# A change to a kernel

A Trainium2 kernel in raw Bass. Each change is traced through the code before it is run; then its result is given, and at the end why.

## The inputs

From the reference program:

~~~python
D_MODEL = 1024
BATCH = 1
SEQ = 512
DEPTH = 2
CTX_LEN = 256
GRID_W = 64
EPS = 1e-6
ROPE_BASE = 10000.0
Q_BLOCK = 128
f32 = jnp.float32
H_A = 4
DH_A = 64
DV_A = 2 * DH_A
A_W = H_A * DV_A
H_B = 4
DH_B = 128
B_W = H_B * DH_B
GDN_CHUNK = 64
CONV_K = 5
H_C = 8
DH_C = 128
WIN_R = 8
WIN_C = 16
MIX_ODD = H_C * DH_C
MIX_EVEN = A_W + B_W
EVEN_IN = 3 * A_W + 4 * B_W + 4 * H_B
EVEN_CUTS = [A_W, 2 * A_W, 3 * A_W, 3 * A_W + 3 * B_W, 3 * A_W + 4 * B_W]
FF_HIDDEN = ((8 * D_MODEL // 3 + 255) // 256) * 256
N_EVEN = (DEPTH + 1) // 2
N_ODD = DEPTH // 2
N_MIXERS = 3
PLE_DIM = 256
D_FF = 4 * D_MODEL
RMS_EPS = 1e-6
SC_WIDTH = 3
ATTN_HEAD_DIM = 128
ATTN_HEADS_PER_GROUP = D_MODEL // ATTN_HEAD_DIM
DILATED_PATTERNS = ((128, 1), (512, 4), (2048, 16))
N_ATTN_GROUPS = len(DILATED_PATTERNS)
ROPE_THETA = 500000.0
ROPE_DIM = ATTN_HEAD_DIM // 4
D_RNN = 1280
N_LRU_BLOCKS = 10
LRU_BLOCK = D_RNN // N_LRU_BLOCKS
LRU_CONV_WIDTH = 4
LRU_C = 8.0
_drawn_inputs = setup_inputs
def setup_inputs(seed=0):
    out = dict(first_inputs(seed))
    for name, value in second_inputs(seed + 1).items():
        if name != "x":
            out[name + "_2"] = value
    return out
def setup_inputs(seed=0):
    import zlib
    import numpy as np
    out = dict(_drawn_inputs(seed))
    spreads = {}
    factors = {'norm_mix': 7.424,
     'norm_ffn': 4.554,
     'diff_qk_gain': 8.0,
     'diff_lambda': 8.0,
     'diff_subln': 52.936,
     'gdn_norm': 8.0,
     'na_qk_gain': 8.0,
     'na_rpb': 64.0,
     'norm_ple_2': 200.0,
     'norm_mix_2': 7.492,
     'norm_mlp_2': 33.485,
     'p_2': 8.0,
     'attn_w_qkv_2': 3.185,
     'attn_w_o_2': 3.198,
     'ple_w_gate_2': 8.0,
     'ple_w_proj_2': 8.0}
    for name, (base, spread) in spreads.items():
        noise = np.random.default_rng([zlib.crc32(name.encode()), seed]).standard_normal(out[name].shape)
        drawn = base * np.exp(spread * noise) if base else spread * noise
        out[name] = __import__('jax').numpy.asarray(drawn.astype(out[name].dtype))
    for name, factor in factors.items():
        out[name] = (out[name] * factor).astype(out[name].dtype)
    return out
~~~

## The kernel

This version passes the check below. Parts that the changes do not touch are left out, as marked.

~~~python
from contextlib import ExitStack
import numpy as np
import concourse.bass as bass
from concourse import mybir
P = 128
D = 1024
KD = D // P
LAT, CTX = 512, 256
T = LAT + CTX
NT = T // P
HD = 128
FF = 2816
# ... lines 13 to 38 left out
def shape_constants():
    c = {}
    p = np.arange(P)
    c["ident"] = np.eye(P)
# ... lines 43 to 84 left out
    for name, width in parts:
# ... lines 86 to 88 left out
CONST_PARTS = [("ident", P), ("ones", P), ("sel", 2), ("sel16", 16), ("half", P), ("rotA", P), ("upto", 2 * P),
# ... lines 90 to 129 left out
def views(nc, ctx):
# ... lines 131 to 139 left out
    psl = ctx.enter_context(nc.psum_tensor("ps_lin", [P, 2, 1024], F32))
    psc = ctx.enter_context(nc.psum_tensor("ps_c", [P, 1024], F32))
# ... lines 142 to 213 left out
    m["PROD"] = [psc[:, LAT:1024], psl[:, 1, LAT:1024], psl[:, 0, 0:LAT], psl[:, 0, LAT:1024], psl[:, 1, 0:LAT],
# ... lines 215 to 226 left out
    for name, width in (("down0", T), ("down1", LAT)):
# ... lines 228 to 256 left out
LATE = ("mix2", "mlp2", "ple2", "mix3", "mlp3", "ple3")
# ... lines 258 to 275 left out
    def loop(self, count, per, body, first=0):
# ... lines 277 to 284 left out
def network(nc, a):
    with ExitStack() as ctx:
        m = views(nc, ctx)
        s = Sems(nc, ctx)
        X, H, O, psl, psc, psd = (m[k] for k in ("X", "H", "O", "psl", "psc", "psd"))
        ident, ones, WC, WR = m["ident"], m["ones"], m["WC"], m["WR"]
# ... lines 291 to 296 left out
        DECAY0 = [whole(psl[:, d, :]) for d in range(2)]
# ... lines 298 to 305 left out
        def made(n, i, first=False):
# ... lines 307 to 309 left out
        def _(sp):
# ... lines 311 to 401 left out
            def strassen_fills(name, prev, fill):
                _, base, ev, half = STRASSEN[name]
# ... lines 404 to 414 left out
            def strassen_done(name):
                _, base, ev, half = STRASSEN[name]
# ... lines 417 to 426 left out
            def down_phase(name, w, free, then=None):
                _, base, _, groups = DOWN[name]
# ... lines 429 to 441 left out
            def down_over(name):
                _, base, _, groups = DOWN[name]
                sp.wait_ge(s.u_m, 7 * (base + 4 * len(groups)))
            def down_done(name):
                _, base, _, groups = DOWN[name]
# ... lines 447 to 490 left out
                for k in range(2):
                    load(m["WP"][k], v[:, k, :, :], s.ple_in)
            def ple_phase(l, then=None):
                w, base = a["ple_w_gate_2"][l], STRASSEN[f"ple{l}"][1]
                for sl in range(2):
                    down_done(f"mdown{l}")(sl)
                    fill_cols(w, sl, sl * 256)
                if then is not None:
                    then()
                for sl in range(2):
                    sp.wait_ge(s.u_m, 7 * (base + sl) + 3)
                    fill_cols(w, sl, 512 + sl * 256)
            def positions():
                down_over("mdown0")
                sp.dma_start(m["DT"][:, 0, :].bitcast(I32), a["pos"]).then_inc(s.pos_in, 16)
                load(m["band"], a["band"], s.band_in)
            mlp_up_phase(0, "sc_out")
            down_phase("mdown0", a["mlp_w_down_2"][0], strassen_done("mup0"), lambda: ple_load(0))
            ple_phase(0, positions)
            w = a["attn_w_qkv_2"]
            b = BUFS["dil"]
            def dil_head(h, first):
                _, base, _, _ = STRASSEN["dil"]
                v = w.rearrange("(k p) n -> p k n", p=P)
                for g in range(4):
                    if first and g < 2:
                        strassen_done("ple0")(g)
                    else:
                        sp.wait_ge(s.u_m, 7 * (base + 4 * h + g - 2) + 4)
                    fill_pair(w, g % 2, [g * D + h * P, (3 + g) * D + h * P] if g < 3 else
                              [7 * D + h * P, 8 * D + h * P])
                    if g == 1:
                        if first:
                            sp.wait_ge(s.u_m, 7 * base)
                        else:
                            for q in range(2):
                                sp.wait_ge(buf_full[q], b + h)
                        for j in range(2):
                            load(m["WV0"][:, 4 * j:4 * j + 4, :], v[:, 4 * j:4 * j + 4, ds(6 * D + h * P, P)], s.v0_in)
            dil_head(0, True)
            with sp.Fori(1, 8) as h:
                dil_head(h, False)
            def last_slots_done(sl):
                sp.wait_ge(s.u_m, 7 * (STRASSEN["dil"][1] + 30 + sl) + 4)
            cols_phase("dil_out", a["attn_w_o_2"], 2, first_free=last_slots_done)
            mlp_up_phase(1, "dil_out")
            down_phase("mdown1", a["mlp_w_down_2"][1], strassen_done("mup1"), lambda: ple_load(1))
            ple_phase(1)
            for k in range(KD):
                sp.wait_ge(s.h_new, H_COUNT["final"] - KD + k + 1)
                sp.dma_start(a["out"][:, k, :], H[:, k, 0:LAT]).then_inc(s.stored, 16)
            sp.wait_ge(s.stored, 16 * KD)
        @block.tensor
        def _(pe):
            mm = pe.matmul
            def steps(out, pairs):
# ... lines 547 to 552 stand in the diff
                for j, (lhs, rhs) in enumerate(pairs):
                    if norm_of in LATE and j == KD - 1:
                        square_sum(norm_of, width)
                    if norm_of:
                        pe.wait_ge(s.h_new, H_COUNT[norm_of] - KD + j + 1)
                    if conv:
                        pe.wait_ge(s.o_conv, j + 1)
                    if between is not None and j == len(pairs) // 2:
                        between()
                    for u, v in parts(width):
                        last = mm(psl[:, par, u:v], lhs, rhs[:, u:v], start=(j == 0),
                                  stop=(j == len(pairs) - 1))
                last.then_inc(buf_full[par], 1)
            def begun(name, n, k0, k1, width):
                if k0 == 0:
                    pe.wait_ge(ring_full[0], 32 * (FILLS[name] + 1))
                    pe.wait_ge(buf_free[n], BUFS[name])
                for k in range(k0, k1):
                    for u, v in parts(width):
                        last = mm(psl[:, n, u:v], WC[0][:, k, n * P:(n + 1) * P], O[:, k, u:v], start=(k == 0),
                                  stop=(k == KD - 1))
                if k1 == KD:
                    last.then_inc(buf_full[n], 1)
            def cols_phase(name, iters, width, src=H, norm_of=None, conv=False, ahead=0):
                f, b = FILLS[name], BUFS[name]
                def two(i, first):
                    for sl in range(2):
                        pe.wait_ge(ring_full[sl], 32 * (f + i + 1))
                        for n in range(2):
                            head = first and sl == n == 0
                            if first and sl == 0 and n < ahead:
                                begun(name, n, KD - 1, KD, width)
                                continue
                            product(n, b + 2 * i + sl, [(WC[sl][:, k, n * P:(n + 1) * P], src[:, k, :])
                                                        for k in range(KD)], width,
                                    norm_of=norm_of if head else None, conv=conv and head)
                two(0, True)
                with pe.Fori(1, iters) as i:
                    two(i, False)
            def down_phase(name, over=True):
                st, base, ev, groups = DOWN[name]
                src, width, (_, weights, _), sums = m["DOWN"][name]
                hw, f, G = width // 2, FILLS[name], len(groups)
                prod = [v[:, 0:hw] for v in m["PROD"]]
                shared = sum_order(name, [p for p in range(len(sums)) if p not in HERE[name]])
                local = sum_order(name, HERE[name])
                sums_first = range(G - 1) if st < 2 else ()
                there = sum(5 * (len(m["DOWN"][x][3]) - len(HERE[x])) for x in list(DOWN)[:st])
                here = sum(5 * len(HERE[x]) for x in list(DOWN)[:st])
                for q in range(4 * G):
                    sl, c, g = q % 2, q // G, q % G
                    n, e, np_ = base + q, ev + c, groups[g]
                    raw, ws = WC[sl], weights[sl]
                    def four(i, lhs, rhs, order=None):
                        for j in range(np_):
                            p = 4 * g + j
# ... lines 609 to 622 left out
                    if q and q not in sums_first:
                        raw_products()
                    pe.wait_ge(s.u_ws, n + 1)
                    if g == 0:
                        pe.wait_ge(s.u_free, 3 * e - 1)
                    four(5, ws["sum"][:, :, 0:P], lambda p: src[:, 2 * p + 1, hw:width])
                    four(2, ws["sum"][:, :, P:2 * P], lambda p: src[:, 2 * p, 0:hw])
                    if q in sums_first:
                        if g == 0:
                            pe.wait_ge(s.u_out, 2 * e)
                        four(6, ws["21-11"], lambda p: sums[p][4], 0)
                        four(7, ws["12-22"], lambda p: sums[p][3], 1)
                        four(1, ws["11+22"], lambda p: sums[p][2], 2)
                        raw_products()
                        continue
                    if q == 0:
                        raw_products()
                    if g == 0:
                        pe.wait_ge(s.u_free, 3 * e)
                    four(1, ws["11+22"], lambda p: sums[p][2], 2)
                    if g == 0:
                        pe.wait_ge(s.u_out, 2 * e)
                    four(7, ws["12-22"], lambda p: sums[p][3], 1)
                    four(6, ws["21-11"], lambda p: sums[p][4], 0)
                if over:
                    pe.wait_ge(s.u_out, 2 * (ev + 4))
            def strassen(name, width, of, over=True, between=None, own=None):
                inputs_first = of not in LATE
                st, base, ev, half = STRASSEN[name]
                sums, weights, _ = m["STR"][name]
                hw, f = width // 2, FILLS[name]
                m1, m2, m3, m4, m5, m6, m7 = (v[:, 0:hw] for v in m["PROD"])
                b12_22, b21_11, b11_22, b21_22, b11_12 = sums
                B11, B22 = H[:, 0:KD:2, 0:hw], H[:, 1:KD:2, hw:width]
                for q in range(2):
                    pe.wait_ge(buf_free[q], BUFS[name])
                def slot(i, sl):
                    n, e = base + 2 * i + sl, ev + 2 * i + sl
                    raw, ws = WC[sl], weights[sl]
                    first, reused = isinstance(i, int) and i == sl == 0, not isinstance(n, int) or n > 0
                    def four(out, lhs, rhs, ready):
                        for j in range(4):
                            if first and ready is None:
                                pe.wait_ge(s.h_new, H_COUNT[of] - KD + 2 * j + 2)
                            elif first:
                                pe.wait_ge(s.u_bs, 20 * st + ready(j))
                            last = mm(out, lhs[:, j, :], rhs[:, j, :], start=(j == 0), stop=(j == 3))
                        last.then_inc(s.u_m, 1)
                    def raw_products():
                        if reused:
                            pe.wait_ge(s.u_copy, 2 * e)
                        four(m3, raw[:, 0:KD:2, 0:P], b12_22, lambda j: 2 * j + 1)
                        four(m4, raw[:, 1:KD:2, P:2 * P], b21_11, lambda j: 2 * j + 2)
                    pe.wait_ge(ring_full[sl], 32 * (f + i + 1))
                    if not (first and inputs_first):
                        raw_products()
# ... lines 679 to 684 stand in the diff
                        raw_products()
                    if first and own is not None:
                        pe.wait_ge(s.ple_out, own + 2)
                    if first and not inputs_first:
                        square_sum(of, width)
                    if reused:
                        pe.wait_ge(s.u_free, 3 * e)
                    four(m1, ws["11+22"], b11_22, lambda j: 8 + 3 * j + 1)
                    if reused:
                        pe.wait_ge(s.u_out, 2 * e)
                    four(m7, ws["12-22"], b21_22, lambda j: 8 + 3 * j + 2)
                    if between is not None:
                        between(4 * i + 2 * sl)
                    four(m6, ws["21-11"], b11_12, lambda j: 8 + 3 * j + 3)
                    if between is not None:
                        between(4 * i + 2 * sl + 1)
                for sl in range(2):
                    slot(0, sl)
                if between is not None:
                    for sl in range(2):
                        slot(1, sl)
                else:
                    with pe.Fori(1, half) as i:
                        for sl in range(2):
                            slot(i, sl)
                if over:
                    pe.wait_ge(s.u_out, 2 * (ev + 2 * half))
                else:
                    pe.wait_ge(s.u_copy, 2 * (ev + 2 * half))
                    pe.wait_ge(s.u_free, 3 * (ev + 2 * half) - 1)
            def norm(name, width):
                for k in range(KD):
                    pe.wait_ge(s.n_sq, k + 1)
                    for u, v in parts(width):
                        last = mm(psc[:, u:v], ones, m["SQ"][:, k % 2, u:v], start=(k == 0), stop=(k == KD - 1))
                    last.then_inc(s.n_mm, 1)
            def square_sum(name, width):
                pe.wait_ge(s.n_acc, ACC_COUNT[name])
                for u, v in parts(width):
                    mm(psc[:, u:v], ones, m["RS"][:, 1, u:v], start=True, stop=False)
                pe.wait_ge(s.n_sq, H_COUNT[name])
                for u, v in parts(width):
                    last = mm(psc[:, u:v], ones, m["SQ"][:, 1, u:v], start=False, stop=True)
                last.then_inc(s.n_mm, 1)
            def wait_h(name):
                pe.wait_ge(s.h_new, H_COUNT[name])
            pe.wait_ge(s.const_in, 16)
            def modulate(out, weights):
                for k in range(KD):
                    j = k % 4
                    last = mm(out[32 * j:32 * j + 32, :], m["SC"][:, k, :], weights[:, k, :], start=(k < 4), stop=(k >= 4))
                last.then_inc(s.mod_mm, 1)
            def gather(out, rows, n):
                for c in range(n):
                    last = mm(out[:, 2 * c:2 * c + 2], rows[:, c * P:(c + 1) * P], m["sel"], start=True, stop=True)
                last.then_inc(s.mod_sum, 1)
            norm("mix0", T)
            pe.wait_ge(s.cc_ready, 2)
            for n in range(5):
                if n < 4:
                    pe.wait_ge(mod_in[n], 16)
                    if n >= 2:
                        pe.wait_ge(s.mod_out, n - 1)
                    modulate(psl[:, n % 2, 0:LAT], m["W0"][:, n, :].rearrange("p (k n) -> p k n", k=KD))
# ... lines 749 to 758 stand in the diff
                        if norm_of and t == 0:
                            pe.wait_ge(s.h_new, H_COUNT[norm_of] - KD + k + 1)
                        last = mm(psl[:, t % 2, 0:width], H[:, k, t * P:(t + 1) * P], weights[:, k, :],
                                  start=(k == 0), stop=(k == KD - 1))
                    last.then_inc(buf_full[t % 2], 1)
                    if t == 0 and behind_first is not None:
                        behind_first()
            pe.wait_ge(s.wg_in, 16)
            for u, v in parts(T):
                for k in range(KD):
                    j = k % 4
                    last = mm(psd[32 * j:32 * j + 32, u:v], m["WG"][:, k, :], H[:, k, u:v], start=(k < 4), stop=(k >= 4))
            last.then_inc(s.g_raw, 1)
            def gates():
                pe.wait_ge(s.g_act, 1)
                for t in range(NT):
                    last = mm(psd[:, t * 16:(t + 1) * 16], m["GR"][:, t * P:(t + 1) * P], m["sel16"], start=True, stop=True)
                last.then_inc(s.g_raw, 1)
            values(BUFS["even_v"], m["WV"], FILLS["even_v"], behind_first=gates)
            pe.wait_ge(s.const_rest, 16)
            pe.wait_ge(s.g_ready, 4)
            for d in range(2):
                last = mm(psd[:, 512 + d * 24:512 + d * 24 + 24].rearrange("p (t h) -> p t h", t=NT),
                          m["upto"][:, d, :], m["e_la"][:, :, 4 * d:4 * d + 4], start=True, stop=True)
            last.then_inc(s.g_raw, 1)
            for q in range(2):
                pe.wait_ge(buf_free[q], BUFS["even_b"])
            pe.wait_ge(s.g_ready, 6)
            PR, PT = m["PR"], m["PT"]
            fb, bb = FILLS["even_b"], BUFS["even_b"]
            def later(h, sl, n, between=None):
                pe.wait_ge(ring_full[sl], 32 * (fb + h + 1))
                product(n, bb + 2 * h + sl, [(WC[sl][:, k, n * P:(n + 1) * P], H[:, k, :]) for k in range(KD)], T,
                        between=between)
            def mod_slot(h, j):
                if j == 1:
                    pe.wait_ge(s.mod_new, h)
                if j:
                    pe.wait_ge(s.mod_out, 4 + MOD_STEPS * h + j)
                    gather(psd[:, 8 * (j - 1):8 * j], m["AT"], 4)
                if j < MOD_STEPS:
                    pe.wait_ge(s.mod_full, 16 * (MOD_STEPS * h + j + 1))
                    modulate(psd[:, LAT:2 * LAT], m["WX"])
            with pe.Fori(0, H_EVEN) as h:
                for j, ps in enumerate([psc, psl[:, 1, :]]):
                    pe.wait_ge(s.d_sq, 2 * h + j + 1)
                    if j:
                        pe.wait_ge(buf_free[1], bb + 2 * h)
                    for u, v in parts(T):
                        last = mm(ps[:, u:v], m["half"], m["SQ"][:, j, u:v], start=True, stop=True)
                    last.then_inc(s.d_ms, 1)
                later(h, 0, 0)
                mod_slot(h, 0)
                for j, (q, ps) in enumerate([("QN", psc[:, 0:LAT]), ("KN", psc[:, LAT:2 * LAT])]):
                    pe.wait_ge(s.d_norm, 2 * h + j + 1)
                    mm(ps, m["rotA"], m[q][:, 0:LAT], start=True, stop=True).then_inc(s.d_rot, 1)
# ... lines 815 to 881 left out
            def delta_head(h):
# ... lines 883 to 897 left out
                for t in range(NT):
                    last = pe.transpose(psl[:, 0, t * P:(t + 1) * P], gv[:, t * P:(t + 1) * P], ident)
# ... lines 900 to 902 left out
                for t in range(NT):
                    last = pe.transpose(psl[:, 1, t * P:(t + 1) * P], gk[:, t * P:(t + 1) * P], ident)
# ... lines 905 to 954 left out
                                  start=True, stop=True)
                    last.then_inc(s.r_ycy, 1)
                for e in range(1, LEVELS):
                    if e == LAST:
                        for d in range(2):
                            last_products(d)
                        for d in range(2):
                            last_updates(d)
                        continue
                    for g in range(3):
                        masked_products(e, g)
                    for g in range(3):
                        updates(e, g)
                    if n is not None and e == 2:
                        pe.wait_ge(s.r_kq_out, 2 * h + 2)
                        delta_sums(n, 0, SIDE)
                    if n is not None and e == 3:
                        pe.wait_ge(s.r_ln, 2 * n + 1)
                        delta_sums(n, 1, SIDE)
                    if n is not None and e == 4:
                        pe.wait_ge(s.r_ln, 2 * n + 2)
                        delta_decay(n, 0, SIDE)
                    if n is not None and e == 5:
                        pe.wait_ge(s.r_qe, 2 * n + 1)
                        delta_decay(n, 1, SIDE)
                for d in range(2):
                    pe.wait_ge(s.r_ops, OPS_STEPS * h + 4 + d)
                    pe.wait_ge(s.r_y, R_Y * (h + 1) + d - 1)
                    for t in range(NT):
                        j = d * NT + t
                        last = mm(psl[:, d, t * P:(t + 1) * P], m["nwT"][:, j, :], gY[:, j, :], start=True, stop=True)
                    last.then_inc(s.r_w, 1)
                pe.wait_ge(s.r_ops, OPS_STEPS * (h + 1))
                pe.wait_ge(s.r_aqk, 2 * h + 2)
                for i in range(NT):
                    n = 12 * h + 2 * i
                    for d in range(2):
                        j = d * NT + TILES[d][i]
                        at = slice(d * 512, d * 512 + P)
                        if i == 0:
                            pe.wait_ge(s.r_w_out, 2 * h + d + 1)
                        else:
                            pe.wait_ge(s.r_state, n + d - 1)
                        last = mm(psc[:, at], gY[:, j, :], m["bv"][:, j, :], start=True, stop=(i == 0))
                        if i:
                            last = mm(psc[:, at], m["nwT"][:, j, :], m["gst"][:, d, :], start=False, stop=True)
                        last.then_inc(s.r_u, 1)
                    for d in range(2):
                        j = d * NT + TILES[d][i]
                        at = slice(d * 512, d * 512 + P)
                        pe.wait_ge(s.r_u_out, n + d + 1)
                        if i:
                            pe.wait_ge(s.r_o, n + d - 1)
                            mm(psl[:, d, 512:512 + P], m["gst"][:, d, :], qg[:, j, :], start=True, stop=False)
                        mm(psl[:, d, 512:512 + P], m["gu"][:, d, :], m["aqk"][:, j, :], start=(i == 0), stop=True)\
# ... lines 1010 to 1019 stand in the diff
            pe.wait_ge(s.r_state, 12 * H_EVEN)
            pe.wait_ge(s.r_o, 12 * H_EVEN)
            pe.wait_ge(s.o_new, 2 * H_EVEN - 1)
            begun("even_out", 0, 0, 2, T)
            delta_out_sums(H_EVEN - 1, whole(psc))
            begun("even_out", 0, 2, KD - 1, T)
            pe.wait_ge(s.o_new, 2 * H_EVEN)
            cols_phase("even_out", 2, T, O, ahead=1)
            square_sum("ffn0", T)
# ... lines 1029 to 1034 stand in the diff
            values(BUFS["odd_v"] + 3, m["WV1"], width=2 * P)
            NPT, SB = m["NPT"], m["SB"]
            def raw_q(h, out):
                pe.wait_ge(ring_full[h % 2], 32 * (FILLS["near_qk"] + h // 2 + 1))
                steps(out, [(WC[h % 2][:, k, 0:P], H[:, k, 0:LAT]) for k in range(KD)]).then_inc(s.a_lin, 1)
            def raw_k(h, k0, k1):
                for k in range(k0, k1):
                    for u, v in parts(T):
                        last = mm(psd[:, u:v], WC[h % 2][:, k, P:2 * P], H[:, k, u:v], start=(k == 0), stop=(k == KD - 1))
                if k1 == KD:
                    last.then_inc(s.a_lin, 1)
            def late_values(h, t0, t1):
                if t0 == 0:
                    pe.wait_ge(s.v1_in, 64)
                    pe.wait_ge(s.a_ln, 2 * H_ODD)
                    pe.wait_ge(s.a_raw, H_ODD + h + 2)
                c = (h - (H_ODD - 2)) * P
                for t in range(t0, t1):
                    last = steps(psd[:, t * P:(t + 1) * P],
                                 [(H[:, k, t * P:(t + 1) * P], WC[0][:, k, c:c + P]) for k in range(KD)])
                last.then_inc(s.a_lin, 1)
            def mean_square(h, j, out):
                w = (T, LAT)[j]
                pe.wait_ge(s.a_sq, 2 * h + 2 - j)
                for u, v in parts(w):
                    last = mm(out[:, u:v], ones, m["SQ"][:, 1 - j, u:v], start=True, stop=True)
                last.then_inc(s.a_ms, 1)
            def scores(g):
                h, i = g // 4, g % 4
                if i == 0:
                    pe.wait_ge(s.a_norm, 2 * h + 2)
                if g >= 2:
                    pe.wait_ge(s.a_s_out, g - 1)
                for u, v in parts(T):
                    last = mm(psl[:, g % 2, u:v], m["NQN"][h % 2][:, i * P:(i + 1) * P], m["NKN"][h % 2][:, u:v],
                              start=True, stop=True)
                last.then_inc(s.a_s, 1)
            def turn(g):
                pe.wait_ge(s.a_p, g + 1)
                pe.wait_ge(s.a_pt, g)
                if g % 4 == 0:
                    pe.wait_ge(s.a_o, g // 4)
                for b in range(NT):
                    last = pe.transpose(psc[:, b * P:(b + 1) * P], SB[:, g % 4, b * P:(b + 1) * P], ident)
                last.then_inc(s.a_turn, 1)
            def attend(h):
                pe.wait_ge(s.a_pt, 4 * h + 4)
                if h >= H_ODD - 2:
                    pe.wait_ge(s.a_raw, H_ODD + h + 3)
                steps(psc[:, 0:LAT], [(m["VO"][:, b, h * P:(h + 1) * P], NPT[:, b, :]) for b in range(NT)])\
                    .then_inc(s.a_pv, 1)
            raw_q(0, psc[:, 0:LAT])
            raw_k(0, 0, KD)
            pe.wait_ge(s.a_raw, 1)
            raw_q(1, psc[:, 0:LAT])
            for q in range(2):
                pe.wait_ge(buf_free[q], BUFS["odd_out"])
                mean_square(0, q, psl[:, q, :])
            pe.wait_ge(s.a_raw, 2)
            raw_k(1, 0, 6)
            scores(0)
            raw_k(1, 6, KD)
            scores(1)
            for h in range(H_ODD):
                g = 4 * h
                scores(g + 2)
                if h:
                    attend(h - 1)
                if h + 1 < H_ODD:
                    pe.wait_ge(s.a_raw, 2 * h + 4)
                    mean_square(h + 1, 0, psd)
                turn(g)
                scores(g + 3)
                if h + 1 < H_ODD:
                    pe.wait_ge(s.a_ln, 2 * h + 3)
                    mean_square(h + 1, 1, psd)
                if h + 2 < H_ODD:
                    raw_q(h + 2, psd[:, LAT:2 * LAT])
                if h == H_ODD - 1:
                    late_values(h, 0, 3)
                turn(g + 1)
                if h + 1 < H_ODD:
                    scores(g + 4)
                if h + 2 < H_ODD:
                    pe.wait_ge(s.a_ln, 2 * h + 4)
                    pe.wait_ge(s.a_raw, 2 * h + 5)
                    raw_k(h + 2, 0, 5)
                if h == H_ODD - 2:
                    late_values(h, 0, 3)
                if h == H_ODD - 1:
                    late_values(h, 3, 6)
                turn(g + 2)
                if h + 1 < H_ODD:
                    scores(g + 5)
                if h + 2 < H_ODD:
                    raw_k(h + 2, 5, KD)
                if h == H_ODD - 2:
                    late_values(h, 3, 6)
                turn(g + 3)
            attend(H_ODD - 1)
            pe.wait_ge(s.a_o, H_ODD)
            cols_phase("odd_out", 2, LAT, O)
            square_sum("ffn1", LAT)
            strassen("up1", LAT, "ffn1")
            pe.wait_ge(s.up_new, 2 * KF)
# ... lines 1140 to 1145 stand in the diff
                pe.wait_ge(s.ple_in, 48 * (l + 1))
                def projection(c, out):
                    steps(out, [(m["WP"][k][:, c // 2, c % 2 * P:c % 2 * P + P], m["PE2"][:, k, :]) for k in range(2)])\
                        .then_inc(s.ple_m, 1)
                def later(q):
                    if q < KD - 2:
                        if q == 0:
                            pe.wait_ge(s.n_rs, NORMS.index(f"ple{2 + l}") + 1)
                        pe.wait_ge(s.ple_out, KD * l + q + 2)
                        projection(q + 2, psc[:, 0:LAT])
                projection(0, psc[:, 0:LAT])
                pe.wait_ge(s.u_free, 3 * STRASSEN[name][2])
                projection(1, psc[:, LAT:1024])
                strassen(name, LAT, f"ple{2 + l}", over=l == 1, between=later, own=KD * l)
            strassen("sc_in", LAT, "mix2", over=False)
            cols_phase("sc_out", 2, LAT, O, conv=True)
            mlp(0)
            f, b = FILLS["dil"], BUFS["dil"]
            DV, DR, DSB, DPT = m["DV"], m["DR"], m["DSB"], m["DPT"]
            def dil_scores(h, i):
                ps = [psc, psd][i % 2]
                if i >= 2:
                    pe.wait_ge(s.l_s_out, 4 * h + i - 1)
                r = slice(i * P, (i + 1) * P)
                mm(ps[:, 0:LAT], DR[:, 0, r], DR[:, 1, :], start=True, stop=True)
                for g in (1, 2):
                    last = mm(ps[:, LAT + (g - 1) * P:LAT + g * P], DR[:, 2 * g, r], DR[:, 2 * g + 1, r],
                              start=True, stop=True)
                last.then_inc(s.l_s, 1)
            def dil_turn(h, i):
                pe.wait_ge(s.l_p, 4 * h + i + 1)
                if i:
                    pe.wait_ge(s.l_pt, 4 * h + i)
                else:
                    pe.wait_ge(s.l_s_out, 4 * h + 4)
                for bl in range(NT):
                    last = pe.transpose(psc[:, bl * P:(bl + 1) * P], DSB[:, i, bl * P:(bl + 1) * P], ident)
                last.then_inc(s.l_turn, 1)
            def dil_values(h, i):
                pe.wait_ge(s.l_pt, 4 * h + i + 1)
                vals = [DV[:, 0, bl * P:(bl + 1) * P] for bl in range(4)]
                vals += [DV[:, g, i * P:(i + 1) * P] for g in (1, 2)]
                steps(psd[:, i * P:(i + 1) * P], [(v, DPT[:, bl, :]) for bl, v in enumerate(vals)])\
                    .then_inc(s.l_pv, 1)
            st, base, ev, _ = STRASSEN["dil"]
            (b12_22, b21_11, b11_22, b21_22, b11_12), weights, _ = m["STR"]["dil"]
            m1, m2, m3, m4, m5, m6, m7 = m["PRODQ"]
            B11, B22 = H[:, 0:KD:2, 0:256], H[:, 1:KD:2, 256:LAT]
            def dil_head(h, before):
                def slot(g):
                    n, e = base + 4 * h + g, ev + 4 * h + g
                    raw, ws, first = WC[g % 2], weights[g % 2], before is None and g == 0
                    def four(out, lhs, rhs, ready):
                        if g == 3:
                            for t in range(2):
                                c = slice(t * P, (t + 1) * P)
                                last = steps(out[:, c], [(rhs[:, j, c], lhs[:, j, :]) for j in range(4)])
                            last.then_inc(s.u_m, 1)
                            return
                        for j in range(4):
                            if first and ready is None:
                                pe.wait_ge(s.h_new, H_COUNT["mix3"] - KD + 2 * j + 2)
                            elif first:
                                pe.wait_ge(s.u_bs, 20 * st + ready(j))
                            last = mm(out, lhs[:, j, :], rhs[:, j, :], start=(j == 0), stop=(j == 3))
                        last.then_inc(s.u_m, 1)
                    def raw_products():
                        pe.wait_ge(s.u_copy, 2 * e)
                        if g == 0:
                            pe.wait_ge(buf_free[0], b + h)
                        four(m3, raw[:, 0:KD:2, 0:P], b12_22, lambda j: 2 * j + 1)
                        four(m4, raw[:, 1:KD:2, P:2 * P], b21_11, lambda j: 2 * j + 2)
                    pe.wait_ge(ring_full[g % 2], 32 * (f + 2 * h + g // 2 + 1))
                    if first:
                        for q in range(2):
                            pe.wait_ge(buf_free[q], b)
                    else:
# ... lines 1223 to 1228 stand in the diff
                    if before is not None and g < 2:
                        dil_turn(before, 2 * g)
                    four(m2, ws["sum"][:, :, P:2 * P], B11, None)
                    if first:
                        raw_products()
                        square_sum("mix3", LAT)
                    pe.wait_ge(s.u_free, 3 * e)
                    if g == 0:
                        pe.wait_ge(buf_free[1], b + h)
                    four(m1, ws["11+22"], b11_22, lambda j: 8 + 3 * j + 1)
                    if before is not None and g < 2:
                        dil_values(before, 2 * g)
                    pe.wait_ge(s.u_out, 2 * e)
                    four(m7, ws["12-22"], b21_22, lambda j: 8 + 3 * j + 2)
                    four(m6, ws["21-11"], b11_12, lambda j: 8 + 3 * j + 3)
                    if before is not None and g < 2:
                        dil_turn(before, 2 * g + 1)
                    if first:
                        pe.wait_ge(s.l_rs, 1)
                        for t in range(NRES):
                            last = mm(psd[:, t:t + 1], m["RSP"][:, t * P:(t + 1) * P], ident[:, 0:1], start=True, stop=True)
                        last.then_inc(s.l_rs, 1)
                    return e
                def v_tiles(par):
                    for t in (2 * par, 2 * par + 1):
                        tok = slice(t * P, (t + 1) * P)
                        last = steps(psl[:, par, tok], [(H[:, k, tok], m["WV0"][:, k, :]) for k in range(KD)])
                    last.then_inc(buf_full[par], 1)
                for g in range(4):
                    e = slot(g)
                pe.wait_ge(s.v0_in, 32 * (h + 1))
                pe.wait_ge(s.u_copy, 2 * e + 2)
                v_tiles(0)
                pe.wait_ge(s.l_rope, 6 * h + 6)
                if before is not None:
                    pe.wait_ge(s.l_o, h)
                dil_scores(h, 0)
                pe.wait_ge(s.u_free, 3 * e + 3)
                v_tiles(1)
                pe.wait_ge(s.u_out, 2 * e + 2)
                for i in range(1, 4):
                    dil_scores(h, i)
            dil_head(0, None)
            with pe.Fori(1, 8) as h:
                dil_head(h, h - 1)
            pe.wait_ge(s.l_o, 7)
            begun("dil_out", 0, 0, KD - 1, LAT)
            for i in range(4):
                dil_turn(7, i)
                if i == 3:
                    begun("dil_out", 1, 0, KD - 1, LAT)
                dil_values(7, i)
            pe.wait_ge(s.l_o, 8)
            cols_phase("dil_out", 2, LAT, O, ahead=2)
            mlp(1)
            square_sum("final", LAT)
# ... lines 1285 to 1300 left out
        def _(act):
# ... lines 1302 to 1331 left out
            def product_copies(name, c):
# ... lines 1333 to 1337 left out
                for i in range(2):
                    act.wait_ge(s.u_m, 7 * n + i + 1)
                    fn(m["DOWN"][name][2][2][i], m["PROD"][2 + i][:, 0:hw], ACT.Copy).then_inc(s.u_copy, 1)
# ... lines 1341 to 1454 left out
            def log_of(n, j, places):
# ... lines 1456 to 1462 left out
                last.then_inc(s.r_ln, 1)
            def rstd_of_head(n):
                for j in range(2):
                    act.wait_ge(s.r_ln, 2 * n + j + 1)
# ... lines 1467 to 1556 left out
            for d in range(2):
                exp_rows(0, d, DECAY0[d])
# ... lines 1559 to 1566 left out
            def strassen(name, width, then=None, loop=True):
                _, base, ev, half = STRASSEN[name]
                hw = width // 2
                m3, m4 = (m["PROD"][j][:, 0:hw] for j in (2, 3))
# ... lines 1571 to 1592 left out
            def swiglu(l, width):
                _, _, ev, _ = STRASSEN[f"up{l}"]
# ... lines 1595 to 1742 left out
            _, base, ev, _ = STRASSEN["dil"]
# ... lines 1744 to 1776 left out
        def _(dve):
# ... lines 1778 to 1817 left out
            def weight_sums(stage, i, sl):
                _, base, _, _ = STRASSEN[stage]
# ... lines 1820 to 1830 left out
            def down_sums(name, q):
                _, base, _, groups = DOWN[name]
                block_sums(base + q, q % 2, FILLS[name] + q // 2 + 1, m["DOWN"][name][2][1][q % 2],
                           groups[q % len(groups)])
            def hidden_sums(name, pairs):
                src, width, _, sums = m["DOWN"][name]
# ... lines 1837 to 1843 left out
            def down(name, add_to, next_h=None):
                st, base, ev, groups = DOWN[name]
                _, width, (_, _, (c3, c4, d, e)), _ = m["DOWN"][name]
                hw, G = width // 2, len(groups)
                m1, m2, _, _, m5, m6, m7 = (v[:, 0:hw] for v in m["PROD"])
# ... lines 1849 to 1854 left out
                for q in range(4 * G):
# ... lines 1856 to 1867 left out
                    tt(d, c4, m5, sub)
                    dve.wait_ge(s.u_m, 7 * n + 4)
                    tt(e, c3, m2, sub)
                    tt(c3, m5, c3, add).then_inc(s.u_free, 1)
# ... lines 1872 to 1903 left out
            def combine(stage, u, outs, width, first=False):
                _, base, ev, _ = STRASSEN[stage]
                hw, n, o = width // 2, base + u, ev + u
                c3, c4, d, e = m["STR"][stage][2]
                m1, m2, _, _, m5, m6, m7 = (v[:, 0:hw] for v in m["PROD"])
# ... lines 1909 to 1911 left out
                tt(t1[:, hw:width], m5, c3, add)
                dve.wait_ge(s.u_copy, 2 * o + 2)
                tt(d, c4, m5, sub).then_inc(s.u_free, 1)
# ... lines 1915 to 2023 left out
            def diff_head(h):
# ... lines 2025 to 2043 left out
                def scales(i):
# ... lines 2045 to 2047 left out
                    ts(m["DG"][:, z, :], ident, RZ[:, z:z + 1], None, mul)
                    ts(m["DG"][:, z + 1, :], ident, RZ[:, z + 1:z + 2], m["lam"][:, 2:3], mul, mul)\
# ... lines 2050 to 2095 left out
            def delta_head(h):
# ... lines 2097 to 2104 left out
                for d in range(2):
# ... lines 2106 to 2108 left out
                    tt(half(m["gX"], d), over_tiles(ident), half(m["gC"], d), sub).then_inc(s.r_x, 1)
# ... lines 2110 to 2179 left out
            for d in range(2):
                differences(0, d, DECAY0[d])
# ... lines 2182 to 2187 left out
            def swiglu(l, width):
                _, _, ev, _ = STRASSEN[f"up{l}"]
# ... lines 2190 to 2279 left out
            def last_gates(l, u):
                _, base, ev, _ = STRASSEN[f"ple{l}"]
                hw, n, o, c = LAT // 2, base + u, ev + u, 2 * u
                c3, c4, d, e = m["STR"]["ple0"][2]
                m1, m2, _, _, m5, m6, m7 = (v[:, 0:hw] for v in m["PROD"])
# ... lines 2285 to 2287 left out
                chain(tt(t1[:, hw:LAT], m5, c3, add))
                dve.wait_ge(s.u_copy, 2 * o + 2)
                tt(d, c4, m5, sub).then_inc(s.u_free, 1)
# ... lines 2291 to 2312 left out
            def mlp(l):
                hid = flat(m["HIDM"])
                _, _, ev, _ = STRASSEN[f"mup{l}"]
# ... lines 2316 to 2391 left out
            _, base, ev, _ = STRASSEN["dil"]
            c3, c4, d, e = m["STR"]["dil"][2]
            m1, m2, _, _, m5, m6, m7 = m["PRODQ"]
            def dil_head(h, first=False):
                def slot(g):
# ... lines 2397 to 2402 left out
                    tt(t1[:, 256:LAT], m5, c3, add)
                    dve.wait_ge(s.u_copy, 2 * o + 2)
                    tt(d, c4, m5, sub).then_inc(s.u_free, 1)
# ... lines 2406 to 2463 left out
        def _(pool):
# ... lines 2465 to 2578 left out
            def hidden_sums(name):
                st, base, _, groups = DOWN[name]
                src, width, _, sums = m["DOWN"][name]
# ... lines 2582 to 2592 left out
            def dil_weight_sums(h, g):
                _, base, _, _ = STRASSEN["dil"]
# ... lines 2595 to 2621 left out
def kernel(**inputs):
# ... lines 2623 to 2636 left out
    first = [RPB_PAD + 15 + RPB_C * (1 - p // GRID) - p % GRID for p in range(P)]
# ... lines 2638 to 2645 left out
    arrays = {
        "const": np.concatenate([consts[k] for k, _ in CONST_PARTS], 1),
        "cols": np.ascontiguousarray(np.concatenate([cols[k] for k, _ in COL_PARTS], 1)),
# ... lines 2649 to 2667 left out
~~~

## The check

Each version is built for the chip and then run in the instruction-level simulator with its race detector on. The run must end, and the outputs must be finite and agree with the reference within bounds. A version can fail by a data race, a semaphore race, a deadlock, NaN or inf, wrong values, a read of memory that it has not written, or a refusal by the build. The simulator fills memory that was never written with NaN and refuses most reads of bytes that still belong to an earlier tile.

## Change 1, to the kernel above

~~~diff
--- before.py
+++ after.py
@@ -547,6 +547,9 @@
                 for j, (lhs, rhs) in enumerate(pairs):
                     last = mm(out, lhs, rhs, start=(j == 0), stop=(j == len(pairs) - 1))
                 return last
+            def keep(n):
+                for _ in range(n):
+                    mm(psc[:, 1024 - P:1024], ident, ident, start=True, stop=True)
             def product(par, c, pairs, width, norm_of=None, conv=False, between=None):
                 if not isinstance(c, int) or c > 0:
                     pe.wait_ge(buf_free[par], c)
@@ -679,6 +682,8 @@
                     pe.wait_ge(s.u_ws, n + 1)
                     if reused:
                         pe.wait_ge(s.u_free, 3 * e - 1)
+                    if first and inputs_first:
+                        keep(24 if width == T else 18)
                     four(m5, ws["sum"][:, :, 0:P], B22, None)
                     four(m2, ws["sum"][:, :, P:2 * P], B11, None)
                     if first and inputs_first:
@@ -749,10 +754,13 @@
                 if n:
                     pe.wait_ge(s.mod_out, n)
                     gather(psd[:, 8 * (n - 1):8 * n], m["AT0"][:, (n - 1) % 2, :], 4)
+            keep(12)
             cols_phase("even_qk", 2, T, norm_of="mix0")
             def values(b, weights, f=None, norm_of=None, behind_first=None, width=LAT):
                 for t in range(NT):
                     pe.wait_ge(buf_free[t % 2], b + t // 2)
+                    if norm_of and t == 0:
+                        keep(22)
                     for k in range(KD):
                         if f is not None and t == 0 and k % 4 == 0:
                             pe.wait_ge(ring_full[k // 4], 32 * (f + 1))
@@ -1010,10 +1018,12 @@
                             .then_inc(s.r_oT, 1)
                         mm(psl[:, d, 0:P], m["kg"][:, j, :], m["gu"][:, d, :], start=True, stop=True)\
                             .then_inc(s.r_kv, 1)
+            keep(13)
             for d in range(2):
                 delta_decay(0, d, DECAY0[d])
             for j in range(2):
                 delta_sums(0, j, SUMS0[j])
+            keep(20)
             for h in range(H_EVEN):
                 delta_head(h)
             pe.wait_ge(s.r_u_out, 12 * H_EVEN)
@@ -1029,6 +1039,7 @@
             strassen("up0", T, "ffn0")
             pe.wait_ge(s.up_new, KF)
             down_phase("down0")
+            keep(8)
             square_sum("mix1", T)
             values(BUFS["odd_v"], m["WV"], FILLS["odd_v"], norm_of="mix1")
             pe.wait_ge(s.v1_in, 32)
@@ -1140,6 +1151,7 @@
             down_phase("down1")
             def mlp(l):
                 strassen(f"mup{l}", LAT, f"mlp{2 + l}")
+                keep(9)
                 pe.wait_ge(s.hid_new, (l + 1) * KM)
                 down_phase(f"mdown{l}", over=False)
                 name = f"ple{l}"
@@ -1223,6 +1235,8 @@
                         raw_products()
                     pe.wait_ge(s.u_ws, n + 1)
                     pe.wait_ge(s.u_free, 3 * e - 1)
+                    if first:
+                        keep(20)
                     four(m5, ws["sum"][:, :, 0:P], B22, None)
                     if before is not None and g in (1, 2):
                         dil_values(before, 2 * g - 1)
~~~

### Trace

1. The hunks, in order.
- `keep(n)`: n matmuls, `ident` against `ident`, into `psc[:, 896:1024]`, `start=True, stop=True`. No wait and no increment.
- `strassen`, before m5 of the first slot when `of` is not in LATE: 24 (T) or 18 (LAT) of them.
- `keep(12)` before `even_qk`.
- `keep(22)` in `values`, t = 0, when `norm_of` is given.
- `keep(13)` and `keep(20)` around the first `delta_decay` and `delta_sums`.
- `keep(8)` after `down_phase("down0")`.
- `keep(9)` after each `strassen(f"mup{l}")`.
- `keep(20)` in the first slot of `dil`, before m5.

2. The operand. `psc` is `[P, 1024]` F32, so 4096 bytes per partition, which is two banks of 2 KiB: columns 0..511 and 512..1023. Columns 896..1023 are the last 512 bytes of the second bank. The output is 128 columns and lies in one bank. `ident` is `[P, P]` and a PE operand already in `pe.transpose(..., ident)`. PE waits `s.const_in` for 16 before `norm("mix0", T)`, ahead of every call; the load itself is left out, but the first part of `CONST_PARTS` is `ident`. The instruction is legal and reads written data.

3. Do the new matmuls meet any waits or counts? They increment nothing, so every `u_m`, `n_mm` and `buf_full` total is unchanged. PE adds no wait. No cycle and no semaphore race can come from them.

4. Do they destroy bytes that are needed? Among the neighbours in `psc` are these. `square_sum` and `norm` of width T write columns 0..767. m1 is `m["PROD"][0]`, `psc[:, 512:1024]` cut to `hw`: 384 columns for T, so 512..895; 256 for LAT, so 512..767. Those end exactly at or before 896. The wide users are `projection(1, psc[:,LAT:1024])` and the `KN` product in `psc[:, LAT:2 * LAT]`. The projection ahead of the `dil` call belongs to `ple0`; its strassen waits `pe.wait_ge(s.ple_out, own + 2)` before writing m1, so it is consumed before the `dil` call. `KN` is consumed inside the loop over `H_EVEN`; the lines that end that loop are left out. Byte overlap does not show.

5. Do the cleared bits harm an open group? The Trainium skill's PSUM page states that a first matmul clears the written-bits of the whole bank on the quadrants it writes, not the data. An open group in columns 512..1023 of `psc` would therefore lose its sum. At the strassen call `square_sum` has ended with `stop=True`. At `keep(8)` its first half has not begun, because the call is in front of it. At `keep(22)` both halves are done. In `dil` the call precedes `square_sum("mix3", LAT)`, which only uses bank 0. No printed group is open, so sums stay right.

6. The remaining question is the bank. The same page says two engines on one bank and quadrant at once collide, disjoint columns included, and that the guard must be by bank. All 128 partitions are written, so every quadrant is involved. Each site therefore needs an order against readers of `psc` columns 512..1023.

7. `keep(8)`: `down_phase("down0")` has `over=True` and ends with `pe.wait_ge(s.u_out, 2 * (ev + 4))`. All outputs of the phase are then combined, m1 included. Ordered.

8. `keep(9)`: `strassen(f"mup{l}", ...)` also has `over=True` and ends with `pe.wait_ge(s.u_out, 2 * (ev + 2 * half))`. Ordered in the same way.

9. `keep(22)`. PE's sequence is `square_sum("mix1", T)`, then `values(BUFS["odd_v"], ...)`. `square_sum` writes `psc[:, 0:512]` and `psc[:, 512:768]`, and the last matmul does `last.then_inc(s.n_mm, 1)`. That increment tells another engine to read the sum of squares from `psc`; the reading line is left out, but PE cannot read PSUM and GpSimd and DMA cannot reach it, so it is ScalarE or VectorE, and columns 512..767 have to be read for T = 768. Next on PE is `pe.wait_ge(buf_free[0], b + 0)`. That counts readers of `psl[:, 0]` and belongs to earlier tiles; nothing ties it to the reading of `psc`. Then come the 22 matmuls into 896..1023.

10. Is there a wait that comes between? The one that would show the norm finished is `pe.wait_ge(s.h_new, H_COUNT[norm_of] - KD + k + 1)`, because H is scaled with the result. It stands inside `for k in range(KD)`, after the call. So the matmuls start straight behind the increment and run while the reader takes 512..767 from the same bank. The 22 of them are likely to span the very time of that read. The old code first touched this bank again after `h_new`.

11. The strassen call for `up0` has the same shape. `square_sum("ffn0", T)` precedes; in the first slot `reused` depends on `n > 0`, and the waits passed are `buf_free`, `ring_full[0]` and `u_ws`, all about weights and `psl`. `four(m5, ..., None)` waits `h_new` only afterwards. Whether `u_ws` happens to come after the read is in left-out lines. For `up1`, width LAT, the sum lies in bank 0 and this question does not arise.

12. The `dil` call: `ple0` runs with `over=l == 1`, so False, and ends with `s.u_free` at `3 * (...) - 1`. m1 is guarded in the old code by `u_free` at `3 * e`, one increment later. The new call stands after `3 * e - 1` only, so VectorE may still read m1 at 512..767 of the bank. Again disjoint columns, one bank, no order.

13. `keep(12)`: norm "mix0" of width T wrote both banks, but waits on `mod_out` up to 4 follow; whether these come after the read is left out. `keep(20)` after `delta_sums(0, j, SUMS0[j])` depends on `SUMS0`, also left out. `DECAY0` takes both `psl` halves.

14. Does the old code tolerate such sharing? The printed layout avoids it: `PROD` gives each product its own half of 1024 columns, the state loop uses `slice(d * 512, d * 512 + P)`, and `raw_q` writes `psd[:, LAT:2 * LAT]` beside a reader of the lower half. A detector that compares only bytes would let columns 896..1023 through, since they are disjoint from everything in step 4; that is the way this version could pass.

15. Ranking. The first certain meeting is step 9, with step 11 possibly earlier and step 12 later. Values, counts and space hold. The forecast is a PSUM bank conflict between the filler matmuls and the reader of the T-wide sum of squares, with a pass as the alternative if only bytes are compared.

Verdict before the run: it fails with a data race (chance of passing: 40 in 100).

### Result

The version failed with a data race.

~~~text
PsumBankConflict: PSUM bank conflict (core 0): Activation READ(ps_c) and the earlier PE WRITE(ps_c) both use PSUM bank 5, partitions 0-31, and nothing orders them: the earlier instruction is PE instruction #1169 and engine Activation is only synchronized with PE instructions through #1159.
Prior Instruction I-1594 :  PE Matmult out=[dt.float32@ps_c_set+896:[[1024, 128], [1, 128]]] in=[dt.float32@const_set:[[3923, 128], [1, 128]], dt.float32@const_set:[[3923, 128], [1, 128]]] start_tensor_calc=True stop_tensor_calc=True tile_size=(128, 128) tile_position=(0, 0) 
Current Instruction I-9012 : ACT Activation out=[dt.float32@rstd_set+512:[[1536, 128], [1, 256]]] in=[dt.float32@ps_c_set+512:[[1024, 128], [1, 256]], dt.float32@small_set:[[880, 128], [1, 1]], 1, 0] func=ActivationFunctionType.Ln  update:S[r_ln]++1
~~~

## Trying a fix

Activation reads ps_c columns 512 to 767 for a Ln that raises r_ln. PE instruction #1169, an ident-by-ident filler, wrote columns from 896 in the same bank 5, and Activation knows PE only through #1159. The reader is log_of after delta_sums for head 0. Likely #1159 ends the first of those sums, making #1169 the eighth of the keep(20) before delta_head; keep(13) stands ahead of the sums. SUMS0 is not printed. With both head-0 logs finished the filler is ordered: rstd_of_head waits 2 * n + j + 1, so r_ln at 2. The same slip stands in three more places: keep(24) and keep(22) follow T-wide square sums without waiting for their reader, and keep(20) in dil waits one u_free short of m1's guard. Waits keep the fillers and their printed target.

~~~diff
--- before.py
+++ after.py
@@ -684,4 +684,6 @@
                         pe.wait_ge(s.u_free, 3 * e - 1)
                     if first and inputs_first:
+                        if width == T:
+                            pe.wait_ge(s.h_new, H_COUNT[of] - KD + 2)
                         keep(24 if width == T else 18)
                     four(m5, ws["sum"][:, :, 0:P], B22, None)
@@ -761,4 +763,5 @@
                     pe.wait_ge(buf_free[t % 2], b + t // 2)
                     if norm_of and t == 0:
+                        pe.wait_ge(s.h_new, H_COUNT[norm_of] - KD + 1)
                         keep(22)
                     for k in range(KD):
@@ -1024,4 +1027,5 @@
             for j in range(2):
                 delta_sums(0, j, SUMS0[j])
+            pe.wait_ge(s.r_ln, 2)
             keep(20)
             for h in range(H_EVEN):
@@ -1237,4 +1241,5 @@
                     pe.wait_ge(s.u_free, 3 * e - 1)
                     if first:
+                        pe.wait_ge(s.u_free, 3 * e)
                         keep(20)
                     four(m5, ws["sum"][:, :, 0:P], B22, None)
~~~

With r_ln at 2 both head-0 reads precede the fillers. The h_new counts are those PE already waits for next, and u_free at 3 * e already guards m1, so no count changes and these waits add no cycle. The new risk is r_ln: the logs must need nothing that PE issues later, which is likely. A reader in left-out lines could still meet keep(8), keep(9) or the fillers of up1, though the closing u_out waits argue against it. Chance of passing: 85 in 100.

The patched version passed the check.

The run confirms that the reported conflict is gone. The patched version was not run on a chip. The patch cures this fault. No run tested the other three hunks alone, and "stands in three more places" is a guess for `keep(24)` and for `keep(20)` in `dil`, since left-out lines decide whether `u_ws` already orders them. The forecast counts closing `u_out` waits in favour of `up1` too, but none leads directly into it: `cols_phase("odd_out", ...)` and `square_sum("ffn1", LAT)` stand in front of it. The `h_new` waits give up filling the wait for the first tiles.

## Why change 1 failed

The rule that decides the case, from the message and from the Trainium skill's PSUM page, is that two engines on one bank and quadrant need an order even at disjoint columns.

Before the change PE had no write to `psc` between `delta_sums(0, j, SUMS0[j])` and `delta_head(0)`. The next write stood inside `delta_head`, behind that head's own waits, which are likely in the left-out lines.

A chip would be harmed whenever the accesses overlap: the skill page gives `PSUM_COLLISION`, status 1004, and mostly wrong data for the reader.

The trace in hindsight. The forecast was right. The class was reached through the bank rule in step 6, but at another site: step 9 blamed `keep(22)` and the "mix1" norm, while the message's `r_ln` points to `keep(20)` in the even mixer.

Step 13 named that call and left it open because `SUMS0` is not printed. Step 15 is false in "The first certain meeting is step 9, with step 11 possibly earlier": the reported meeting comes before both.

The result settles step 14's doubt: the detector compares banks. Step 14 is also false in "they are disjoint from everything in step 4": the projection and the `KN` product span columns 512..1023 and so cover 896..1023, and step 4 sets them apart by order, not by columns.

Steps 9, 11 and 12 were not run as separate faults, and steps 11 and 12 rest partly on left-out lines. The patched version adds a wait at each of these sites, so its pass does not show which of them was needed.

To carry over. When filler matmuls are added to a PSUM tensor, check that each call is ordered, directly or through other waits, against every other engine's accesses to the same bank and quadrants, those before it and those after it. Unused columns do not suffice, and a call just behind a product that another engine is about to read is the first to check.
